# A change to a kernel

A Trainium2 kernel in Tile for eight cores. Each change is traced through the code before it is run; then its result is given, and at the end why.

## The inputs

From the reference program:

~~~python
D_MODEL = 2048
BATCH = 1
SEQ = 512
DEPTH = 1
N_META = 16
EPS = 1e-6
MLA_HEADS = 16
Q_LORA = 512
KV_LORA = 512
QK_NOPE = 128
QK_ROPE = 64
V_HEAD = 128
ROPE_THETA = 10000.0
Q_BLOCK = 128
SSM_WIDTH = 1024
SSM_GROUP = 16
SSM_GROUPS = SSM_WIDTH // SSM_GROUP
SSM_STATE = 64
DT_MIN = 1e-3
DT_MAX = 1e-1
N_BRANCH = 2
D_FF = -(-8 * D_MODEL // (3 * 256)) * 256
OFF_Q = Q_LORA
OFF_KV = OFF_Q + KV_LORA
OFF_KR = OFF_KV + QK_ROPE
OFF_U = OFF_KR + SSM_WIDTH
IN_WIDTH = OFF_U + N_BRANCH * D_MODEL
kernel_name = "hybrid_mla_s5_gated_block"
~~~

## The kernel

This version passes the check below. Parts that the changes do not touch are left out, as marked.

~~~python
import math
import numpy as np
import concourse.bass as bass
from concourse import mybir
AF = mybir.ActivationFunctionType
ALU = mybir.AluOpType
AX = mybir.AxisListType
BF = mybir.dt.bfloat16
HF = mybir.dt.float16
F32 = mybir.dt.float32
ALL = ("core_a", "core_b", "hbm")
GROUPS = [list(range(8))]
D = 2048
T = 528
NT = 512
NM = 16
EPS = 1e-6
OFF_KR = 1024
OFF_U = 1088
OFF_G = 2112
FF = 704
NC = 132
INV2PI = 0.15915494309189535
TWOPI = 6.283185
MAGIC = 12582912.0
NEG = -1.0e30
# ... lines 27 to 48 left out
class Arena:
    def __init__(self, pool, limit):
        self.pool, self.limit, self.used = pool, limit, []
    def __call__(self, name, shape, dtype, life):
# ... lines 53 to 63 left out
        return self.pool.tile(shape, dtype, name=name, tag=name, offset=off)
def _host_tables():
    half = 32
    freqs = (10000.0 ** (-np.arange(half, dtype=np.float32) / half)).astype(np.float32)
    ang = np.arange(T, dtype=np.float32)[:, None] * freqs[None, :]
    c, s = np.cos(ang).T, np.sin(ang).T
    cos = np.concatenate([c, c, c, c], 0)
    sin = np.concatenate([-s, s, -s, s], 0)
    return np.concatenate([cos, sin], 1).astype(np.float16)
ORDERED = {mybir.EngineType.PE, mybir.EngineType.DVE, mybir.EngineType.Activation, mybir.EngineType.Pool}
def kernel(tc, ins, outs):
    with tc.manual_schedule(engines=ORDERED):
        _body(tc, ins, outs)
def _body(tc, ins, outs):
    nc = tc.nc
    out = outs[0]
    V, S, G, PE = nc.vector, nc.scalar, nc.gpsimd, nc.tensor
    pid = nc.partition_id()
    streams = [0]
    def gather(dst, src, pattern="R p f -> S p R f"):
        streams[0] += 1
        with tc.collective(replica_groups=GROUPS, shared_outs=[dst], sems=1, stream=f"s{streams[0] % 4}") as cc:
            (recv,) = cc.sems
            inc = cc.remote_dma_broadcast_einops(dst, src, remote_sem=recv, repeat=pattern)
            cc.wait_inc(recv, inc, acquire=[dst])
    def after(dma, inst):
        tc.add_manual_dep(dma.ins, inst.ins.name,
                          mybir.DependencyInfo(mybir.DependencyClass.Sync, mybir.DependencyReason.DATA), reason="order of loads")
    with tc.sbuf_pool(name="sb", bufs=1) as pool, tc.psum_pool(name="pp", bufs=1) as pp:
        al = Arena(pool, 207 * 1024)
        def P1(name="ps", dtype=F32, w=512):
            return pp.tile([128, w], dtype, tag="ps", bufs=4, name=name)
        def P2(name="ps2"):
            return pp.tile([128, 1024], F32, tag="ps2", bufs=2, name=name)
# ... lines 98 to 102 left out
        V.memset(identf[:], 0.0)
        xm = al("xm", [128, D], BF, (0, 0))
        V.memset(xm[:], 0.0)
        warm = al("warm", [128, 512], BF, (0, 0))
        G.memset(warm[:], 0.0)
# ... lines 108 to 112 left out
        cst = al("cst", [128, 4], F32, (0, 99))
        for i, v in enumerate([EPS, -0.5 * math.log(192.0), 0.25 * TWOPI]):
            V.memset(cst[:, i:i + 1], v)
        c_eps, c_sc, c_q = cst[:, 0:1], cst[:, 1:2], cst[:, 2:3]
        w_in = ins["w_in"]
        xq = [al(f"xq{q}", [128, 4, 512], BF, (0, 0)) for q in range(4)]
        wqkv = [al(f"wqkv{q}", [128, 4, 128], BF, (0, 0)) for q in range(4)]
        def load_x(q):
            nc.sync.dma_start(out=xq[q][:], in_=ins["x"][0, :, 512 * q:512 * q + 512].rearrange("(i p) c -> p i c", p=128))
        def load_w(q):
            nc.sync.dma_start(out=wqkv[q][:], in_=w_in[0, 512 * q:512 * q + 512, bass.ds(pid * 128, 128)].rearrange("(k p) c -> p k c", p=128))
        for f, q in ((load_x, 0), (load_x, 1), (load_w, 0), (load_x, 2), (load_w, 1), (load_x, 3), (load_w, 2), (load_w, 3)):
            f(q)
        ms = al("ms", [128, 256], BF, (0, 0))
        nc.scalar.dma_start(out=ms[:], in_=ins["meta_tokens"][:, :].rearrange("t (s c) -> (t s) c", s=8))
        nc.scalar.dma_start(out=gm[0:16, :], in_=ins["norm_mix"][0, :].rearrange("(k p) -> k p", p=128))
        nc.scalar.dma_start(out=gm[16:20, :], in_=ins["norm_q"][0, :].rearrange("(k p) -> k p", p=128))
        nc.scalar.dma_start(out=gm[20:24, :], in_=ins["norm_kv"][0, :].rearrange("(k p) -> k p", p=128))
        nc.scalar.dma_start(out=xm[0:NM, :], in_=ins["meta_tokens"][:, :])
        S.preload_act_table_set("natural_log_exp_and_others")
        ropetab = nc.inline_tensor(_host_tables(), name="ropetab")
        ropek = al("ropek", [128, 2, 66], HF, (0, 3))
        for a in range(2):
            nc.sync.dma_start(out=ropek[:, a, :], in_=ropetab[:, bass.ds(pid * 66 + a * T, 66)])
        wkr = al("wkr", [128, 16, 64], BF, (0, 2))
        nc.sync.dma_start(out=wkr[:], in_=w_in[0, :, OFF_KR:OFF_U].rearrange("(k p) c -> p k c", p=128))
        L4 = (0, 4)
        lre = al("lre", [128, 4], BF, L4)
        lim = al("lim", [128, 4], BF, L4)
        lst = al("lst", [128, 4], BF, L4)
        for g2 in range(2):
            rows = slice(64 * g2, 64 * g2 + 64)
            nc.sync.dma_start(out=lre[rows, :], in_=ins["ssm_lambda_re"][0].rearrange("(j g) n -> g n j", g=2)[g2])
            nc.sync.dma_start(out=lim[rows, :], in_=ins["ssm_lambda_im"][0].rearrange("(j g) n -> g n j", g=2)[g2])
            nc.sync.dma_start(out=lst[rows, :], in_=ins["ssm_log_step"][0].rearrange("(j g) -> g j", g=2)[g2:g2 + 1].to_broadcast([64, 4]))
        wu = al("wu", [128, 16, 128], BF, (0, 2))
        for z in range(2):
            nc.sync.dma_start(out=wu[:, 8 * z:8 * z + 8], in_=w_in[0, 1024 * z:1024 * z + 1024, bass.ds(pid * 128 + OFF_U, 128)].rearrange("(k p) c -> p k c", p=128))
        wg = al("wg", [128, 2, 16, 256], BF, (0, 4))
        def load_g(b, z):
            return nc.sync.dma_start(out=wg[:, b, 8 * z:8 * z + 8], in_=w_in[0, 1024 * z:1024 * z + 1024, bass.ds(pid * 256 + OFF_G + b * D, 256)].rearrange("(k p) c -> p k c", p=128))
        load_g(0, 0)
        load_g(0, 1)
        wq = al("wq", [128, 4, 384], BF, (0, 3))
        bre = al("bre", [128, 4, 16], BF, L4)
        bim = al("bim", [128, 4, 16], BF, L4)
        cn = [al(f"cn{i}", [128, 2, 64], BF, L4) for i in range(2)]
        dbf = al("dbf", [128, 4], BF, L4)
        rope = al("rope", [128, 2, NT], HF, (0, 3))
        rope_d = lambda: nc.sync.dma_start(out=rope[:], in_=ropetab[:].rearrange("p (a t) -> p a t", a=2)[:, :, NM:T])
        selm = al("selm", [128, 16], F32, (0, 1))
        V.memset(selm[:], 1.0)
        G.affine_select(out=selm[:], in_=selm[:], compare_op=ALU.is_ge, fill=0.0, base=0, pattern=[[-8, 16]], channel_multiplier=1)
        G.affine_select(out=selm[:], in_=selm[:], compare_op=ALU.is_ge, fill=0.0, base=7, pattern=[[8, 16]], channel_multiplier=-1)
# ... lines 167 to 170 left out
        gmb = al("gmb", [128, 16], BF, (0, 2))
# ... lines 172 to 179 left out
        wqg = []
        def lat_mm(k):
            for c in range(2):
                PE.matmul(lat_ps[:, 512 * c:512 * c + 264], lhsT=wqg[k // 4][:, k % 4, :], rhs=xT[:, k, 264 * c:264 * c + 264],
                          start=(k == 0), stop=(k == 15))
        def square(q, i):
            S.activation(junk[:], xq[q][:, i, :], AF.Square, accum_out=ss[:, i, q:q + 1])
        mylat = al("mylat", [128, T + 76], HF, (0, 1))
        G.memset(mylat[:, T + 10:T + 76], 0.0)
        identh = al("identh", [128, 128], HF, (0, 3))
        V.tensor_copy(identh[:], ident[:])
        sst = al("sst", [128, 5], F32, (0, 1))
        V.memset(sst[:], 1.0)
        tri = al("tri", [128, 128], BF, (0, 4))
        Wr = al("Wr", [128, 4, 7, 32], BF, L4)
        Wi = al("Wi", [128, 4, 7, 32], BF, L4)
        ctr = al("ctr", [128, 4, 32], BF, L4)
        cti = al("cti", [128, 4, 32], BF, L4)
        qr = al("qr", [128, 2, NT], HF, (0, 4))
        vv = al("vv", [128, 5, 256], BF, (0, 4))
        pw = al("pw", [128, 8], F32, L4)
        cio = al("cio", [128, NC + 4], F32, L4)
        ioi = al("ioi", [128, NC], mybir.dt.int32, L4)
        G.memset(tri[:], 0.0)
        G.affine_select(out=tri[:], in_=tri[:], compare_op=ALU.is_ge, fill=NEG, base=0,
                        pattern=[[-1, 128]], channel_multiplier=1)
        for t in (ctr, cti):
            G.memset(t[:], 0.0)
        G.memset(vv[:, 0, :], 0.0)
        for i, v in enumerate((1, 2, 3, 4, 3, 2, 1)):
            G.memset(pw[:, i:i + 1], float(v))
        G.iota(ioi[:], pattern=[[1, NC]], base=1, channel_multiplier=0)
        G.tensor_copy(cio[:, 0:NC], ioi[:])
        for k in range(16):
            q, kk = divmod(k, 4)
            tp = P1("tp", BF, 1024)
            for i in range(4):
                PE.transpose(tp[:, 128 * i:128 * i + 128], xq[q][:, i, 128 * kk:128 * kk + 128], ident[:])
            if kk == 0:
                for i in range(4 if q == 3 else 3):
                    square(q, i)
                if q == 0:
                    S.activation(junk[:, 0:256], ms[:], AF.Square, accum_out=ssm[:])
            V.tensor_copy(xT[:, k, NM:T], tp[:, 0:NT])
            if k == 0:
                gps_ = P1("gmps", BF, 1024)
                PE.transpose(gps_[:, 0:128], gm[:], ident[:])
                V.tensor_copy(gmb[:], gps_[:, 0:16])
                V.tensor_copy(gmf[:], gps_[:, 0:24])
                V.tensor_copy(glatf[:], gmf[:, bass.ds(pid + 16, 1)])
            if k == 1:
                tm_ = P1("tpm", BF, 1024)
                for m in range(16):
                    PE.transpose(tm_[:, NM * m:NM * m + NM], xm[:, 128 * m:128 * m + 128], ident[:, 0:NM])
                V.tensor_copy(xT[:, :, 0:NM], tm_[:, 0:256].rearrange("p (k t) -> p k t", k=16))
            if kk == 0:
                t = al(f"wqg{q}", [128, 4, 128], HF, (0, 0))
                (V if q == 3 else G).tensor_tensor(t[:], wqkv[q][:], gmb[:, 4 * q:4 * q + 4].unsqueeze(2).to_broadcast([128, 4, 128]), ALU.mult)
                wqg.append(t)
                if q < 3:
                    G.memset((Wr, Wi, qr)[q][:], 0.0)
            if kk == 1 and q < 3:
                V.scalar_tensor_tensor(junk2[:], xq[q][:, 3, :], 1.0, xq[q][:, 3, :], ALU.mult, ALU.mult, accum_out=ss[:, 3, q:q + 1])
            if k == 12:
# ... lines 244 to 246 left out
            if k == 13:
                V.tensor_reduce(sst[:, 1:5], ss[:], AX.X, ALU.add)
                lnt = al("lnt", [128, 5], F32, (0, 1))
                rbt = al("rbt", [128, 5], F32, (0, 1))
                rb2t = al("rb2t", [128, 5], F32, (0, 3))
                S.activation(lnt[:], sst[:], AF.Ln, bias=c_eps, scale=1.0 / D)
                S.activation(rbt[:], lnt[:], AF.Exp, scale=-0.5)
                S.activation(rb2t[:], lnt[:], AF.Exp, scale=-1.0)
            if k >= 3:
                lat_mm(k - 3)
        lat_mm(13)
        ebm, eb = P1("ebm"), P1("eb")
        PE.matmul(ebm[:, 0:NM], lhsT=rbt[:, 0:1].to_broadcast([128, 128]), rhs=identf[:, 0:NM], start=True, stop=True)
        for i in range(4):
            PE.matmul(eb[:, 128 * i:128 * i + 128], lhsT=rbt[:, i + 1:i + 2].to_broadcast([128, 128]), rhs=identf[:], start=True, stop=True)
        lat_mm(14)
        lat_mm(15)
        def two(ap):
            return ap.rearrange("p (c n) -> p c n", c=2)
        def tiny(name, w=4):
            return al(name, [128, w], F32, L4)
        lr, li, st = tiny("lr"), tiny("li"), tiny("st")
        lrs, ph, kk_, tau, tau4 = tiny("lrs"), tiny("ph"), tiny("kk"), tiny("tau"), tiny("tau4")
        tm, lm, mg = tiny("tm", 28), tiny("lm", 28), tiny("mg", 28)
        cs, rn = tiny("cs", 56), tiny("rn", 56)
        rn4 = tiny("rn4")
        rb = al("rb", [128, T], F32, (1, 4))
        latsq = al("latsq", [128, T], BF, (1, 1))
        latv = two(lat_ps[:])[:, :, 0:264]
        def hT_on(E, k):
            if E is S:
                S.activation(hT[:, k, :], xT[:, k, :], AF.Copy, scale=gmf[:, k:k + 1])
            else:
                V.tensor_scalar(hT[:, k, :], xT[:, k, :], gmf[:, k:k + 1], None, ALU.mult)
        def m7():
            return pw[:, 0:7].unsqueeze(1).to_broadcast([128, 4, 7])
        def v4(ap, b):
            return ap.rearrange("p (j m) -> p j m", j=4)
        def bc(ap, m):
            return ap.unsqueeze(2).to_broadcast([128, 4, m])
        den, t1, t2, nr = tiny("den"), tiny("t1"), tiny("t2"), tiny("nr")
        df = tiny("df")
        chain1 = [
            lambda: V.tensor_copy(lr[:], lre[:]),
            lambda: V.tensor_copy(li[:], lim[:]),
            lambda: V.tensor_tensor(lrs[:], lr[:], st[:], ALU.mult),
            lambda: V.tensor_tensor(ph[:], li[:], st[:], ALU.mult),
            lambda: V.tensor_tensor(v4(lm[:], 7), bc(lrs[:], 7), m7(), ALU.mult),
            lambda: V.tensor_scalar(kk_[:], ph[:], INV2PI, MAGIC, ALU.mult, ALU.add),
        ]
        chain2 = [
            lambda: V.tensor_scalar(kk_[:], kk_[:], MAGIC, None, ALU.subtract),
        ] + [
            (lambda c=c: V.scalar_tensor_tensor(ph[:], kk_[:], -c, ph[:], ALU.mult, ALU.add))
            for c in (6.28125, 1.9340515136718750e-03, 1.2556659146887157e-06)
        ] + [
            lambda: V.tensor_scalar(tau[:], ph[:], INV2PI, None, ALU.mult),
            lambda: V.tensor_scalar(tau4[:], tau[:], 4.0, None, ALU.mult),
            lambda: V.tensor_scalar(rn4[:], tau4[:], MAGIC, None, ALU.add),
            lambda: V.tensor_scalar(rn4[:], rn4[:], MAGIC, None, ALU.subtract),
            lambda: V.tensor_tensor(tau4[:], tau4[:], rn4[:], ALU.subtract),
        ]
        def chain3():
            V.tensor_tensor(v4(tm[:], 7), bc(tau[:], 7), m7(), ALU.mult)
            V.tensor_scalar(cs[:, 0:28], tm[:], 0.25, None, ALU.add)
            V.tensor_copy(cs[:, 28:56], tm[:])
            V.tensor_scalar(rn[:], cs[:], MAGIC, None, ALU.add)
            V.tensor_scalar(rn[:], rn[:], MAGIC, None, ALU.subtract)
            V.tensor_tensor(cs[:], cs[:], rn[:], ALU.subtract)
            V.reciprocal(den[:], den[:])
        def weave(chain, ks):
            ks = list(ks)
            while chain or ks:
                if chain:
                    chain.pop(0)()
                if ks:
                    hT_on(V, ks.pop(0))
        S.activation(st[:], lst[:], AF.Exp)
        hT_on(S, 0)
        hT_on(S, 1)
        S.activation(rb[:, 0:NM], ebm[:, 0:NM], AF.Copy)
        S.activation(rb[:, NM:264], eb[:, 0:248], AF.Copy)
        S.activation(rb[:, 264:T], eb[:, 248:512], AF.Copy)
        S.activation(two(latsq[:]), latv, AF.Square)
        wkg = al("wkg", [128, 16, 128], HF, (1, 2))
        for E, sl in ((V, slice(0, 8)), (G, slice(8, 16))):
            E.tensor_tensor(wkg[:, sl, 0:64], wkr[:, sl], gmb[:, sl].unsqueeze(2).to_broadcast([128, 8, 64]), ALU.mult)
        weave(chain1[:2], [15, 14])
        V.tensor_copy(wkg[:, :, 96:128], wkg[:, :, 0:32])
        G.tensor_copy(wkg[:, :, 64:96], wkg[:, :, 32:64])
        G.tensor_tensor(den[:], lr[:], lr[:], ALU.mult)
        G.tensor_tensor(t1[:], li[:], li[:], ALU.mult)
        G.tensor_tensor(den[:], den[:], t1[:], ALU.add)
        weave(chain1[2:], [13, 12])
        chain2.pop(0)()
        chain2.pop(0)()
        kr_ps = P1("krps")
        u_ps = P2("ups")
        order = [0, 1, 15, 14, 13, 12, 2, 11, 10, 3, 9, 8, 4, 5, 6, 7]
        def u_mm(n):
            k = order[n]
            for c in range(2):
                PE.matmul(u_ps[:, 512 * c:512 * c + 264], lhsT=wu[:, k, :], rhs=hT[:, k, 264 * c:264 * c + 264],
                          start=(n == 0), stop=(n == 15))
        for k in range(16):
            PE.matmul(kr_ps[:, 0:66], lhsT=wkg[:, k, :], rhs=xT[:, k, bass.ds(pid * 66, 66)], start=(k == 0), stop=(k == 15))
            if k % 2 and k < 12:
                u_mm(k // 2)
        ka = al("ka", [64, 66], F32, (1, 3))
        kb = al("kb", [64, 66], F32, (1, 3))
        V.scalar_tensor_tensor(mylat[:, 0:264], lat_ps[:, 0:264], glatf[:, 0:1], rb[:, 0:264], ALU.mult, ALU.mult)
        V.scalar_tensor_tensor(mylat[:, 264:T], lat_ps[:, 512:776], glatf[:, 0:1], rb[:, 264:T], ALU.mult, ALU.mult)
        V.tensor_tensor(ka[:], kr_ps[0:64, 0:66], ropek[0:64, 0, :], ALU.mult)
        V.tensor_tensor(kb[:], kr_ps[64:128, 0:66], ropek[64:128, 1, :], ALU.mult)
        CH = [(0, 128)] + [(NM + 128 * i, NM + 128 * i + 128) for i in range(4)]
        st_ps = P1("stps")
        for c, (a, b) in enumerate(CH):
            PE.matmul(st_ps[:, c:c + 1], lhsT=latsq[:, a:b], rhs=ones[:, 0:1], start=True, stop=True)
        V.tensor_tensor(ka[:], ka[:], kb[:], ALU.add)
        mst = mylat[:, T:T + 10].bitcast(BF).rearrange("p (c z) -> p c z", z=2)
        V.tensor_copy(mst[:, :, 0], st_ps[:, 0:5])
        V.tensor_tensor(mylat[0:64, T + 10:T + 76], ka[:], rb[0:64, bass.ds(pid * 66, 66)], ALU.mult)
        mylat_i = V.tensor_tensor(mst[:, :, 1], st_ps[:, 0:5], mst[:, :, 0], ALU.subtract)
        lat = al("lat", [128, 8, T + 76], HF, (1, 3))
        gather(lat[:], mylat[:])
        S.activation(mg[:], lm[:], AF.Exp)
        for k in range(2, 8):
            hT_on(S, k)
        weave(chain2, [11, 10, 9, 8])
        for n in range(6, 16):
            u_mm(n)
        wqs = al("wqs", [128, 4, 128], BF, (0, 3))
        wqp = al("wqp", [128, 4, 128], BF, (0, 3))
        d = nc.sync.dma_start(out=wq[:], in_=ins["w_q_up"][0].rearrange("(k p) c -> p k c", p=128))
        after(d, mylat_i)
        wkv = al("wkv", [128, 4, 512], BF, (1, 3))
        d = nc.sync.dma_start(out=wkv[:], in_=ins["w_kv_up"][0].rearrange("(k p) c -> p k c", p=128))
        after(d, mylat_i)
        for g2 in range(2):
            rows = slice(64 * g2, 64 * g2 + 64)
            after(nc.sync.dma_start(out=bre[rows], in_=ins["ssm_b_re"][0].rearrange("(j g) n p -> g n j p", g=2)[g2]), mylat_i)
            after(nc.sync.dma_start(out=bim[rows], in_=ins["ssm_b_im"][0].rearrange("(j g) n p -> g n j p", g=2)[g2]), mylat_i)
        for i, n in enumerate(("ssm_c_re", "ssm_c_im")):
            for dup in range(2):
                after(nc.sync.dma_start(out=cn[i][:, dup, :], in_=ins[n][0].rearrange("g p n -> (g p) n")), mylat_i)
        for t in range(4):
            after(nc.sync.dma_start(out=dbf[32 * t:32 * t + 32, :], in_=ins["ssm_d"][0].rearrange("(j g) p -> (g p) j", g=2)), mylat_i)
        after(rope_d(), mylat_i)
        for b, z in ((1, 0), (1, 1)):
            after(load_g(b, z), mylat_i)
        wgu = [al(f"wgu{c}", [128, 4, 2 * FF], BF, ((4, 4, 5, 5)[c], 7)) for c in range(4)]
        def load_ffn(c, dep):
            t = wgu[c]
            rows = slice(512 * c, 512 * c + 512)
            g_, u_ = ins["w_ffn_gate"][0, rows, :], ins["w_ffn_up"][0, rows, :]
            for o, src in ((t[:, :, 0:FF], g_), (t[:, :, FF:FF + 64], u_[:, 640:704]), (t[:, :, FF + 64:2 * FF], u_[:, 0:640])):
                d = nc.sync.dma_start(out=o, in_=src.rearrange("(k p) c -> p k c", p=128))
                after(d, dep)
        krope = al("krope", [128, 8, 66], HF, (2, 4))
        krf = krope[:].rearrange("p r t -> p (r t)")
        uT = al("uT", [128, T], BF, (2, 4))
        U = al("U", [128, 4, NC], BF, (2, 4))
        EC = al("EC", [128, 4 * NC], BF, (1, 4))
        ES = al("ES", [128, 4 * NC], BF, (1, 4))
# ... lines 411 to 414 left out
        def s5_tables():
            V.tensor_tensor(v4(tha[:], NC), tau4[:].unsqueeze(2).to_broadcast([128, 4, NC]),
                            cio[:, 0:NC].unsqueeze(1).to_broadcast([128, 4, NC]), ALU.mult)
            for rr, a in ((rnc, 0.25), (rns, 0.0)):
                V.tensor_scalar(rr[:], tha[:], a, MAGIC, ALU.add, ALU.add)
                V.scalar_tensor_tensor(rr[:], rr[:], MAGIC, tha[:], ALU.subtract, ALU.subtract)
            chain3()
            V.tensor_copy(rho[:], v4(mg[:], 7)[:, :, 3:4].to_broadcast([128, 4, NC]))
            V.memset(rho[:, :, 0:1], 0.0)
        def s5_sin():
            S.activation(EC[:], rnc[:], AF.Sin, scale=-TWOPI, bias=c_q)
            S.activation(ES[:], rns[:], AF.Sin, scale=-TWOPI)
            S.activation(cs[:], cs[:], AF.Sin, scale=TWOPI)
            S.preload_act_table_set("natural_log_exp_and_others")
        ar, ai = tiny("ar", 28), tiny("ai", 28)
        cfr, cfi = tiny("cfr"), tiny("cfi")
        bbr, bbi = al("bbr", [128, 4, 16], F32, L4), al("bbi", [128, 4, 16], F32, L4)
        u1, u2 = al("u1", [128, 4, 16], F32, L4), al("u2", [128, 4, 16], F32, L4)
        u3, u4 = al("u3", [128, 4, 16], F32, L4), al("u4", [128, 4, 16], F32, L4)
        x1, x2 = al("x1", [128, 4, 3, 16], F32, (1, 4)), al("x2", [128, 4, 3, 16], F32, (1, 4))
        x3, x4 = al("x3", [128, 4, 3, 16], F32, (1, 4)), al("x4", [128, 4, 3, 16], F32, (1, 4))
# ... lines 436 to 439 left out
        Mt = al("Mt", [128, 4, 128], BF, (1, 4))
        Wt = al("Wt", [128, 2, 4, 128], BF, (1, 4))
        def s5_b():
            G.tensor_copy(df[:], dbf[:])
            G.tensor_tensor(ar[:], mg[:], cs[:, 0:28], ALU.mult)
            G.tensor_tensor(ai[:], mg[:], cs[:, 28:56], ALU.mult)
            a1r, a1i = v4(ar[:], 7)[:, :, 0], v4(ai[:], 7)[:, :, 0]
            G.tensor_scalar(nr[:], a1r, -1.0, None, ALU.add)
            G.tensor_tensor(t1[:], nr[:], lr[:], ALU.mult)
            G.tensor_tensor(t2[:], a1i, li[:], ALU.mult)
            G.tensor_tensor(cfr[:], t1[:], t2[:], ALU.add)
            G.tensor_tensor(cfr[:], cfr[:], den[:], ALU.mult)
            G.tensor_tensor(t1[:], a1i, lr[:], ALU.mult)
            G.tensor_tensor(t2[:], nr[:], li[:], ALU.mult)
            G.tensor_tensor(cfi[:], t1[:], t2[:], ALU.subtract)
            G.tensor_tensor(cfi[:], cfi[:], den[:], ALU.mult)
            G.tensor_tensor(u1[:], bc(cfr[:], 16), bre[:], ALU.mult)
            G.tensor_tensor(u2[:], bc(cfi[:], 16), bim[:], ALU.mult)
            G.tensor_tensor(u3[:], bc(cfr[:], 16), bim[:], ALU.mult)
            G.tensor_tensor(u4[:], bc(cfi[:], 16), bre[:], ALU.mult)
            G.tensor_tensor(bbr[:], u1[:], u2[:], ALU.subtract)
            G.tensor_tensor(bbi[:], u3[:], u4[:], ALU.add)
            arb = v4(ar[:], 7)[:, :, 4:7].unsqueeze(3).to_broadcast([128, 4, 3, 16])
            aib = v4(ai[:], 7)[:, :, 4:7].unsqueeze(3).to_broadcast([128, 4, 3, 16])
            br3 = bbr[:].unsqueeze(2).to_broadcast([128, 4, 3, 16])
            bi3 = bbi[:].unsqueeze(2).to_broadcast([128, 4, 3, 16])
            G.tensor_tensor(x1[:], arb, br3, ALU.mult)
            G.tensor_tensor(x2[:], aib, bi3, ALU.mult)
            G.tensor_tensor(x3[:], arb, bi3, ALU.mult)
            G.tensor_tensor(x4[:], aib, br3, ALU.mult)
            for g2 in range(2):
                rows, cols = slice(64 * g2, 64 * g2 + 64), slice(16 * g2, 16 * g2 + 16)
                G.tensor_tensor(Wr[rows, :, 0:3, cols], x1[rows], x2[rows], ALU.subtract)
                G.tensor_copy(Wr[rows, :, 3, cols], bbr[rows])
                G.tensor_tensor(Wi[rows, :, 0:3, cols], x3[rows], x4[rows], ALU.add)
                G.tensor_copy(Wi[rows, :, 3, cols], bbi[rows])
        def s5_c():
            arb = v4(ar[:], 7)[:, :, 0:4].unsqueeze(3).to_broadcast([128, 4, 4, 32])
            aib = v4(ai[:], 7)[:, :, 0:4].unsqueeze(3).to_broadcast([128, 4, 4, 32])
            cr4 = ctr[:].unsqueeze(2).to_broadcast([128, 4, 4, 32])
            ci4 = cti[:].unsqueeze(2).to_broadcast([128, 4, 4, 32])
            G.tensor_tensor(y1[:], arb, cr4, ALU.mult)
            G.tensor_tensor(y2[:], aib, ci4, ALU.mult)
            G.tensor_tensor(y3[:], arb, ci4, ALU.mult)
            G.tensor_tensor(y4[:], aib, cr4, ALU.mult)
            G.tensor_tensor(Vr[:], y1[:], y2[:], ALU.add)
            G.tensor_tensor(Vi[:], y3[:], y4[:], ALU.subtract)
        def s5_ct():
            for i, ct in enumerate((ctr, cti)):
                tp = P1("ctp", BF, 1024)
                PE.transpose(tp[:, 0:128], cn[i][:].rearrange("p a n -> p (a n)"), ident[:])
                for g2 in range(2):
                    rows = slice(64 * g2, 64 * g2 + 64)
                    V.tensor_scalar(ct[rows, :, 16 * g2:16 * g2 + 16],
                                    tp[rows, 0:128].rearrange("p (j c) -> p j c", j=4)[:, :, 16 * g2:16 * g2 + 16],
                                    1.0 if i == 0 else -1.0, None, ALU.mult)
        def s5_wt():
            for i, w in enumerate((Wr, Wi)):
                tp = P1("wtp", BF, 1024)
                for j in range(4):
                    PE.transpose(tp[:, 128 * j:128 * j + 128], w[:, j, 0:4, :].rearrange("p i c -> p (i c)"), ident[:])
                S.activation(Wt[:, i].rearrange("p j c -> p (j c)"), tp[:, 0:512], AF.Copy)
        mpsl = []
        def s5_mt_mm():
            mps = P1("mps")
            mpsl.append(mps)
            for j in range(4):
                for t in range(4):
                    o = mps[:, 128 * j + 32 * t:128 * j + 32 * t + 32]
                    PE.matmul(o, lhsT=Wr[:, j, 3 - t:7 - t, :], rhs=ctr[:, j, :], start=True, stop=False)
                    PE.matmul(o, lhsT=Wi[:, j, 3 - t:7 - t, :], rhs=cti[:, j, :], start=False, stop=True)
        def s5_mt():
            mps = mpsl[0]
            for j in range(4):
                V.scalar_tensor_tensor(Mt[:, j, :], ident[:], df[:, j:j + 1], mps[:, 128 * j:128 * j + 128], ALU.mult, ALU.add)
        LS = (3, 4)
# ... lines 516 to 520 left out
        def s5_inject():
            for i, dst in enumerate((wrb, wib)):
                ps = P2("wps2")
                for j in range(4):
                    o = 512 * (j // 2) + NC * (j % 2)
                    PE.matmul(ps[:, o:o + NC], lhsT=Wt[:, i, j, :], rhs=U[:, j, :], start=True, stop=True)
                S.activation(two(dst[:]), two(ps[:])[:, :, 0:264], AF.Copy)
        def scan_a2():
            V.tensor_tensor(wr2[:], sa[:], sb[:], ALU.add)
            V.tensor_tensor(wi2[:], sc[:], sd[:], ALU.subtract)
        def scan_a():
            V.tensor_tensor(sa[:], wrb[:], EC[:], ALU.mult)
            V.tensor_tensor(sb[:], wib[:], ES[:], ALU.mult)
            V.tensor_tensor(sc[:], wib[:], EC[:], ALU.mult)
            V.tensor_tensor(sd[:], wrb[:], ES[:], ALU.mult)
        def scan_b(i):
            rf_ = rho[:].rearrange("p j c -> p (j c)")
            V.tensor_tensor_scan((wrb, wib)[i][:], rf_, (wr2, wi2)[i][:], 0.0, ALU.mult, ALU.add)
        def scan_c():
            V.tensor_tensor(sa[:], wrb[:], EC[:], ALU.mult)
            V.tensor_tensor(sb[:], wib[:], ES[:], ALU.mult)
            V.tensor_tensor(sc[:], wrb[:], ES[:], ALU.mult)
            V.tensor_tensor(sd[:], wib[:], EC[:], ALU.mult)
            V.tensor_tensor(Xr[:].rearrange("p j c -> p (j c)"), sa[:], sb[:], ALU.subtract)
            V.tensor_tensor(Xi[:].rearrange("p j c -> p (j c)"), sc[:], sd[:], ALU.add)
# ... lines 546 to 548 left out
        def s5_y():
            y_ps = P1("yps")
            for j in range(4):
                o = y_ps[:, 128 * j:128 * j + 128]
                PE.matmul(o, lhsT=Mt[:, j, :], rhs=U[:, j, 4:NC], start=True, stop=False)
                PE.matmul(o, lhsT=Vr[:, j].rearrange("p t c -> p (t c)"), rhs=Xr[:, j, 3:NC - 1], start=False, stop=False)
                PE.matmul(o, lhsT=Vi[:, j].rearrange("p t c -> p (t c)"), rhs=Xi[:, j, 3:NC - 1], start=False, stop=True)
            return y_ps
        def s5_out(y_ps):
            S.activation(gy[:], y_ps[:], AF.Gelu_apprx_tanh)
            for j in range(4):
                for t in range(4):
                    E = (G, V, S, V)[t]
                    r = (E.copy if E is S else E.tensor_copy)(yT[32 * j:32 * j + 32, :].rearrange("p (c t) -> p c t", t=4)[:, :, t],
                                      gy[32 * t:32 * t + 32, 128 * j:128 * j + 128])
            gather(yag[:], yT[:])
            return r
# ... lines 566 to 568 left out
        def gate(n):
            bj, part_ = divmod(n, 2)
            b, j = divmod(bj, 2)
            if part_ == 0:
                gate_ps[bj] = P1("gps")
            ps = gate_ps[bj]
            for k in range(8 * part_, 8 * part_ + 8):
                PE.matmul(ps[:], lhsT=wg[:, b, k, 128 * j:128 * j + 128], rhs=hT[:, k, NM:T], start=(k == 0), stop=(k == 15))
        def gate_out(bj):
            gate_n.append(V.tensor_tensor(zg[:, bj, :], gate_ps[bj][:], rb[:, NM:T], ALU.mult))
        rq = al("rq", [128, NT], HF, (3, 3))
# ... lines 580 to 583 left out
        SS = al("SS", [128, 2, 5], F32, (3, 3))
# ... lines 585 to 588 left out
        VT = CH
        def up_q(lhs):
            ps = P1("qps")
            for k in range(4):
                PE.matmul(ps[:], lhsT=lhs(k), rhs=lat[:, k, NM:T], start=(k == 0), stop=(k == 3))
            return ps
# ... lines 595 to 621 left out
        def s5_u():
          for j in range(4):
            for t in range(4):
                (S.copy if t < 3 else G.tensor_copy)(U[32 * t:32 * t + 32, j, :], uT[32 * j:32 * j + 32, :].rearrange("p (c t) -> p c t", t=4)[:, :, t])
# ... lines 626 to 665 left out
        PT = [al(f"PT{h}", [128, 5, NT], BF, (3, 4)) for h in range(2)]
        Pts = {}
        def score(t):
            h, i = divmod(t, 4)
            W = 144 + 128 * i
            nb = i + 2
            sps = P2("sps")
            qsl = slice(128 * i, 128 * i + 128)
            for a, b in [(0, min(W, 512)), (512, W)]:
                if a >= b:
                    continue
                PE.matmul(sps[:, a:b], lhsT=qn[:, h, qsl], rhs=kn[:, h, a:b], start=True, stop=False)
                PE.matmul(sps[:, a:b], lhsT=qr[:, h, qsl], rhs=krf[:, a:b], start=False, stop=False)
                m0 = 16 + 128 * i
                x, y = max(a, m0), b
                PE.matmul(sps[:, x:y], lhsT=ident[:], rhs=tri[:, x - m0:y - m0], start=False, stop=True)
            Pt = al(f"P{t}", [128, W], BF, (3, 4))
            mx = al(f"mx{h}{i}", [128, 1], F32, (3, 4))
            V.tensor_reduce(mx[:], sps[:, 0:W], AX.X, ALU.max, negate=True)
            sm = al(f"sm{h}{i}", [128, 1], F32, (3, 4))
            S.activation(Pt[:, 0:W], sps[:, 0:W], AF.Exp, bias=mx[:, 0:1], accum_out=sm[:, 0:1])
            Pts[t] = (Pt, sm, W)
        def norm(t):
            Pt, sm, W = Pts[t]
            V.reciprocal(sm[:], sm[:])
            return V.tensor_scalar(Pt[:, 0:W], Pt[:, 0:W], sm[:, 0:1], None, ALU.mult)
        def trans(t, E="S"):
            h, i = divmod(t, 4)
            nb = i + 2
            tp = P1("ptp", BF, 1024)
            for b in range(nb):
                a, z = CH[b]
                PE.transpose(tp[:, 128 * b:128 * b + 128], Pts[t][0][:, a:z], ident[:])
            dst = PT[h][:, 0:nb, 128 * i:128 * i + 128]
            src = tp[:, 0:nb * 128].rearrange("p (b q) -> p b q", b=nb)
            if E == "S":
                S.activation(dst, src, AF.Copy)
            else:
                V.tensor_copy(dst, src)
        def pv(h):
            ops = P1("ops")
            for b in range(5):
                q0 = 128 * max(b - 1, 0)
                PE.matmul(ops[:, q0:NT], lhsT=vv[:, b, 128 * h:128 * h + 128], rhs=PT[h][:, b, q0:NT], start=(b == 0), stop=(b == 4))
            mine = al(f"attnm{h}", [128, NT], BF, (3, 4))
            r = S.activation(mine[:], ops[:], AF.Copy)
            gather(attn[h][:], mine[:])
            return r
# ... lines 714 to 739 left out
        scan_a()
        trans(0)
        trans(1)
        score(2)
        score(3)
# ... lines 745 to 747 left out
        norm(3)
        gate_out(1)
        load_ffn(0, gate_n[0])
        load_ffn(1, gate_n[0])
        scan_b(0)
        scan_b(1)
        trans(2)
        trans(3)
        s5_mt_mm()
        score(4)
        pv(0)
        score(5)
        gate(4)
        norm(4)
        norm(5)
        scan_c()
        trans(4)
        trans(5)
        score(6)
        score(7)
        s5_mt()
        gate(5)
        gate_out(2)
        norm(6)
        norm(7)
        y_ps = s5_y()
        s5_out(y_ps)
        trans(6)
        trans(7)
        pv(1)
        gate(6)
        gate(7)
        gate_out(3)
        tz = al("tz", [128, 4, NT], BF, (5, 5))
        tz_i = S.activation(tz[:], zg[:], AF.Tanh, scale=0.5)
        V.tensor_scalar(tz[:, 0:2, :], tz[:, 0:2, :], 0.5, 0.5, ALU.mult, ALU.add)
        V.tensor_scalar(tz[:, 2:4, :], tz[:, 2:4, :], 0.25, 0.25, ALU.mult, ALU.add)
        HT = NT // 2
        def ht(s):
            return slice(HT * s, HT * s + HT)
        def jj(ap):
            return ap.rearrange("p (j t) -> p j t", j=2)
        mix = [al(f"mix{s}", [128, 8, 2, HT], BF, (5, 6)) for s in range(2)]
        def proj(s):
# ... lines 792 to 856 left out
        def rstd2(s):
            rps = P1("rps")
            for a in range(2):
                PE.matmul(rps[:, 0:HT], lhsT=ones[0:8, :], rhs=part2[s][:, HT * a:HT * a + HT], start=(a == 0), stop=(a == 1))
            S.activation(rff[s][:], rps[:, 0:HT], AF.Ln, bias=c_eps, scale=1.0 / D)
            S.activation(rff[s][:], rff[s][:], AF.Exp, scale=-0.5)
# ... lines 863 to 873 left out
        def ffmm(ps, c, s, width=128):
            for r in range(8):
                for j in range(2):
                    k = 2 * r + j
                    PE.matmul(ps, lhsT=wgu[k // 4][:, k % 4, c:c + 128], rhs=h2ag[s][:, r, j, :], start=(k == 0), stop=(k == 15))
# ... lines 879 to 886 left out
        SLOT = {0: ("a", 0), 1: ("a", 1), 2: ("b", 0), 3: ("b", 1), 4: ("c", 0)}
# ... lines 888 to 917 left out
        def merge5(s):
            t, m = ffag[(5, s)]
            for two_ in range(2):
                G.tensor_copy(m[64 * two_:64 * two_ + 64], t[:].rearrange("p (r two) t -> p two r t", two=2)[:, two_])
# ... lines 922 to 995 left out
~~~

## The check

Each version is built for the chip and then run in the instruction-level simulator with its race detector on. The run must end, and the outputs must be finite and agree with the reference within bounds. A version can fail by a data race, a semaphore race, a deadlock, NaN or inf, wrong values, a read of memory that it has not written, or a refusal by the build. The simulator fills memory that was never written with NaN and refuses most reads of bytes that still belong to an earlier tile. Tile gives a tile its slot at its first write; tiles of one tag take their slots in the order in which the code first writes them, while other ready work may be reordered; a deadlock over slots is found when the kernel is built. The race detector takes semaphore waits and drains, with what follows from them, as order. Queue order serves between TensorE's matmuls and transposes, except in the row-tile case below; on another engine it does not order a compute instruction's write after an earlier compute instruction's read, whatever the distance. It also counts as data races, when nothing orders them, two engines on one PSUM bank and 32-partition quadrant, reads included; two matmuls from different row tiles of one tiling mode into one bank and quadrant; and two Pool instructions in which different Q7 cores both read or both write the same 16 partitions, the cores being counted from each operand's start partition. A wait on an engine's compute instruction covers its earlier compute instructions. Most reads of SBUF or PSUM bytes last written under another tensor's name are refused, padding included.

## Change 1, to the kernel above

~~~diff
--- before.py
+++ after.py
@@ -121,21 +121,16 @@
             nc.sync.dma_start(out=xq[q][:], in_=ins["x"][0, :, 512 * q:512 * q + 512].rearrange("(i p) c -> p i c", p=128))
         def load_w(q):
             nc.sync.dma_start(out=wqkv[q][:], in_=w_in[0, 512 * q:512 * q + 512, bass.ds(pid * 128, 128)].rearrange("(k p) c -> p k c", p=128))
-        for f, q in ((load_x, 0), (load_x, 1), (load_w, 0), (load_x, 2), (load_w, 1), (load_x, 3), (load_w, 2), (load_w, 3)):
+        for f, q in ((load_x, 0), (load_x, 1), (load_w, 0), (load_w, 1), (load_x, 2), (load_x, 3), (load_w, 2), (load_w, 3)):
             f(q)
-        ms = al("ms", [128, 256], BF, (0, 0))
-        nc.scalar.dma_start(out=ms[:], in_=ins["meta_tokens"][:, :].rearrange("t (s c) -> (t s) c", s=8))
+        nc.scalar.dma_start(out=xm[0:NM, :], in_=ins["meta_tokens"][:, :])
         nc.scalar.dma_start(out=gm[0:16, :], in_=ins["norm_mix"][0, :].rearrange("(k p) -> k p", p=128))
         nc.scalar.dma_start(out=gm[16:20, :], in_=ins["norm_q"][0, :].rearrange("(k p) -> k p", p=128))
         nc.scalar.dma_start(out=gm[20:24, :], in_=ins["norm_kv"][0, :].rearrange("(k p) -> k p", p=128))
-        nc.scalar.dma_start(out=xm[0:NM, :], in_=ins["meta_tokens"][:, :])
+        ms = al("ms", [128, 256], BF, (0, 0))
+        nc.scalar.dma_start(out=ms[:], in_=ins["meta_tokens"][:, :].rearrange("t (s c) -> (t s) c", s=8))
         S.preload_act_table_set("natural_log_exp_and_others")
         ropetab = nc.inline_tensor(_host_tables(), name="ropetab")
-        ropek = al("ropek", [128, 2, 66], HF, (0, 3))
-        for a in range(2):
-            nc.sync.dma_start(out=ropek[:, a, :], in_=ropetab[:, bass.ds(pid * 66 + a * T, 66)])
-        wkr = al("wkr", [128, 16, 64], BF, (0, 2))
-        nc.sync.dma_start(out=wkr[:], in_=w_in[0, :, OFF_KR:OFF_U].rearrange("(k p) c -> p k c", p=128))
         L4 = (0, 4)
         lre = al("lre", [128, 4], BF, L4)
         lim = al("lim", [128, 4], BF, L4)
@@ -145,6 +140,11 @@
             nc.sync.dma_start(out=lre[rows, :], in_=ins["ssm_lambda_re"][0].rearrange("(j g) n -> g n j", g=2)[g2])
             nc.sync.dma_start(out=lim[rows, :], in_=ins["ssm_lambda_im"][0].rearrange("(j g) n -> g n j", g=2)[g2])
             nc.sync.dma_start(out=lst[rows, :], in_=ins["ssm_log_step"][0].rearrange("(j g) -> g j", g=2)[g2:g2 + 1].to_broadcast([64, 4]))
+        ropek = al("ropek", [128, 2, 66], HF, (0, 3))
+        for a in range(2):
+            nc.sync.dma_start(out=ropek[:, a, :], in_=ropetab[:, bass.ds(pid * 66 + a * T, 66)])
+        wkr = al("wkr", [128, 16, 64], BF, (0, 2))
+        nc.sync.dma_start(out=wkr[:], in_=w_in[0, :, OFF_KR:OFF_U].rearrange("(k p) c -> p k c", p=128))
         wu = al("wu", [128, 16, 128], BF, (0, 2))
         for z in range(2):
             nc.sync.dma_start(out=wu[:, 8 * z:8 * z + 8], in_=w_in[0, 1024 * z:1024 * z + 1024, bass.ds(pid * 128 + OFF_U, 128)].rearrange("(k p) c -> p k c", p=128))
@@ -200,12 +200,63 @@
         pw = al("pw", [128, 8], F32, L4)
         cio = al("cio", [128, NC + 4], F32, L4)
         ioi = al("ioi", [128, NC], mybir.dt.int32, L4)
+        def two(ap):
+            return ap.rearrange("p (c n) -> p c n", c=2)
+        def tiny(name, w=4):
+            return al(name, [128, w], F32, L4)
+        lr, li, st = tiny("lr"), tiny("li"), tiny("st")
+        lrs, ph, kk_, tau, tau4 = tiny("lrs"), tiny("ph"), tiny("kk"), tiny("tau"), tiny("tau4")
+        tm, lm, mg = tiny("tm", 28), tiny("lm", 28), tiny("mg", 28)
+        cs, rn = tiny("cs", 56), tiny("rn", 56)
+        rn4 = tiny("rn4")
+        rb = al("rb", [128, T], F32, (1, 4))
+        latsq = al("latsq", [128, T], BF, (1, 1))
+        def v4(ap, b):
+            return ap.rearrange("p (j m) -> p j m", j=4)
+        def bc(ap, m):
+            return ap.unsqueeze(2).to_broadcast([128, 4, m])
+        den, t1, t2, nr = tiny("den"), tiny("t1"), tiny("t2"), tiny("nr")
+        df = tiny("df")
+        def scale_w(q):
+            t = al(f"wqg{q}", [128, 4, 128], HF, (0, 0))
+            (V if q == 3 else G).tensor_tensor(t[:], wqkv[q][:], gmb[:, 4 * q:4 * q + 4].unsqueeze(2).to_broadcast([128, 4, 128]), ALU.mult)
+            wqg.append(t)
+        def s5_chain():
+            m7 = pw[:, 0:7].unsqueeze(1).to_broadcast([128, 4, 7])
+            S.activation(st[:], lst[:], AF.Exp)
+            G.tensor_copy(lr[:], lre[:])
+            G.tensor_copy(li[:], lim[:])
+            G.tensor_tensor(ph[:], li[:], st[:], ALU.mult)
+            G.tensor_tensor(lrs[:], lr[:], st[:], ALU.mult)
+            G.tensor_scalar(kk_[:], ph[:], INV2PI, MAGIC, ALU.mult, ALU.add)
+            G.tensor_tensor(v4(lm[:], 7), bc(lrs[:], 7), m7, ALU.mult)
+            G.tensor_scalar(kk_[:], kk_[:], MAGIC, None, ALU.subtract)
+            for c in (6.28125, 1.9340515136718750e-03, 1.2556659146887157e-06):
+                G.tensor_scalar(t1[:], kk_[:], -c, None, ALU.mult)
+                G.tensor_tensor(ph[:], t1[:], ph[:], ALU.add)
+            G.tensor_scalar(tau[:], ph[:], INV2PI, None, ALU.mult)
+            G.tensor_scalar(tau4[:], tau[:], 4.0, None, ALU.mult)
+            G.tensor_tensor(v4(tm[:], 7), bc(tau[:], 7), m7, ALU.mult)
+            G.tensor_scalar(rn4[:], tau4[:], MAGIC, None, ALU.add)
+            G.tensor_scalar(cs[:, 0:28], tm[:], 0.25, None, ALU.add)
+            G.tensor_scalar(rn4[:], rn4[:], MAGIC, None, ALU.subtract)
+            G.tensor_copy(cs[:, 28:56], tm[:])
+            G.tensor_tensor(tau4[:], tau4[:], rn4[:], ALU.subtract)
+            G.tensor_scalar(rn[:], cs[:], MAGIC, None, ALU.add)
+            G.tensor_scalar(rn[:], rn[:], MAGIC, None, ALU.subtract)
+            G.tensor_tensor(cs[:], cs[:], rn[:], ALU.subtract)
+            G.tensor_tensor(den[:], lr[:], lr[:], ALU.mult)
+            G.tensor_tensor(t1[:], li[:], li[:], ALU.mult)
+            G.tensor_tensor(den[:], den[:], t1[:], ALU.add)
+            G.memset(qr[:], 0.0)
         G.memset(tri[:], 0.0)
         G.affine_select(out=tri[:], in_=tri[:], compare_op=ALU.is_ge, fill=NEG, base=0,
                         pattern=[[-1, 128]], channel_multiplier=1)
         for t in (ctr, cti):
             G.memset(t[:], 0.0)
         G.memset(vv[:, 0, :], 0.0)
+        for t in (Wr, Wi):
+            G.memset(t[:], 0.0)
         for i, v in enumerate((1, 2, 3, 4, 3, 2, 1)):
             G.memset(pw[:, i:i + 1], float(v))
         G.iota(ioi[:], pattern=[[1, NC]], base=1, channel_multiplier=0)
@@ -221,7 +272,7 @@
                 if q == 0:
                     S.activation(junk[:, 0:256], ms[:], AF.Square, accum_out=ssm[:])
             V.tensor_copy(xT[:, k, NM:T], tp[:, 0:NT])
-            if k == 0:
+            if k == 1:
                 gps_ = P1("gmps", BF, 1024)
                 PE.transpose(gps_[:, 0:128], gm[:], ident[:])
                 V.tensor_copy(gmb[:], gps_[:, 0:16])
@@ -232,12 +283,12 @@
                 for m in range(16):
                     PE.transpose(tm_[:, NM * m:NM * m + NM], xm[:, 128 * m:128 * m + 128], ident[:, 0:NM])
                 V.tensor_copy(xT[:, :, 0:NM], tm_[:, 0:256].rearrange("p (k t) -> p k t", k=16))
-            if kk == 0:
-                t = al(f"wqg{q}", [128, 4, 128], HF, (0, 0))
-                (V if q == 3 else G).tensor_tensor(t[:], wqkv[q][:], gmb[:, 4 * q:4 * q + 4].unsqueeze(2).to_broadcast([128, 4, 128]), ALU.mult)
-                wqg.append(t)
-                if q < 3:
-                    G.memset((Wr, Wi, qr)[q][:], 0.0)
+            if kk == 0 and q:
+                scale_w(q)
+            if k == 1:
+                scale_w(0)
+            if k == 9:
+                s5_chain()
             if kk == 1 and q < 3:
                 V.scalar_tensor_tensor(junk2[:], xq[q][:, 3, :], 1.0, xq[q][:, 3, :], ALU.mult, ALU.mult, accum_out=ss[:, 3, q:q + 1])
             if k == 12:
@@ -261,67 +312,12 @@
             PE.matmul(eb[:, 128 * i:128 * i + 128], lhsT=rbt[:, i + 1:i + 2].to_broadcast([128, 128]), rhs=identf[:], start=True, stop=True)
         lat_mm(14)
         lat_mm(15)
-        def two(ap):
-            return ap.rearrange("p (c n) -> p c n", c=2)
-        def tiny(name, w=4):
-            return al(name, [128, w], F32, L4)
-        lr, li, st = tiny("lr"), tiny("li"), tiny("st")
-        lrs, ph, kk_, tau, tau4 = tiny("lrs"), tiny("ph"), tiny("kk"), tiny("tau"), tiny("tau4")
-        tm, lm, mg = tiny("tm", 28), tiny("lm", 28), tiny("mg", 28)
-        cs, rn = tiny("cs", 56), tiny("rn", 56)
-        rn4 = tiny("rn4")
-        rb = al("rb", [128, T], F32, (1, 4))
-        latsq = al("latsq", [128, T], BF, (1, 1))
         latv = two(lat_ps[:])[:, :, 0:264]
         def hT_on(E, k):
             if E is S:
                 S.activation(hT[:, k, :], xT[:, k, :], AF.Copy, scale=gmf[:, k:k + 1])
             else:
                 V.tensor_scalar(hT[:, k, :], xT[:, k, :], gmf[:, k:k + 1], None, ALU.mult)
-        def m7():
-            return pw[:, 0:7].unsqueeze(1).to_broadcast([128, 4, 7])
-        def v4(ap, b):
-            return ap.rearrange("p (j m) -> p j m", j=4)
-        def bc(ap, m):
-            return ap.unsqueeze(2).to_broadcast([128, 4, m])
-        den, t1, t2, nr = tiny("den"), tiny("t1"), tiny("t2"), tiny("nr")
-        df = tiny("df")
-        chain1 = [
-            lambda: V.tensor_copy(lr[:], lre[:]),
-            lambda: V.tensor_copy(li[:], lim[:]),
-            lambda: V.tensor_tensor(lrs[:], lr[:], st[:], ALU.mult),
-            lambda: V.tensor_tensor(ph[:], li[:], st[:], ALU.mult),
-            lambda: V.tensor_tensor(v4(lm[:], 7), bc(lrs[:], 7), m7(), ALU.mult),
-            lambda: V.tensor_scalar(kk_[:], ph[:], INV2PI, MAGIC, ALU.mult, ALU.add),
-        ]
-        chain2 = [
-            lambda: V.tensor_scalar(kk_[:], kk_[:], MAGIC, None, ALU.subtract),
-        ] + [
-            (lambda c=c: V.scalar_tensor_tensor(ph[:], kk_[:], -c, ph[:], ALU.mult, ALU.add))
-            for c in (6.28125, 1.9340515136718750e-03, 1.2556659146887157e-06)
-        ] + [
-            lambda: V.tensor_scalar(tau[:], ph[:], INV2PI, None, ALU.mult),
-            lambda: V.tensor_scalar(tau4[:], tau[:], 4.0, None, ALU.mult),
-            lambda: V.tensor_scalar(rn4[:], tau4[:], MAGIC, None, ALU.add),
-            lambda: V.tensor_scalar(rn4[:], rn4[:], MAGIC, None, ALU.subtract),
-            lambda: V.tensor_tensor(tau4[:], tau4[:], rn4[:], ALU.subtract),
-        ]
-        def chain3():
-            V.tensor_tensor(v4(tm[:], 7), bc(tau[:], 7), m7(), ALU.mult)
-            V.tensor_scalar(cs[:, 0:28], tm[:], 0.25, None, ALU.add)
-            V.tensor_copy(cs[:, 28:56], tm[:])
-            V.tensor_scalar(rn[:], cs[:], MAGIC, None, ALU.add)
-            V.tensor_scalar(rn[:], rn[:], MAGIC, None, ALU.subtract)
-            V.tensor_tensor(cs[:], cs[:], rn[:], ALU.subtract)
-            V.reciprocal(den[:], den[:])
-        def weave(chain, ks):
-            ks = list(ks)
-            while chain or ks:
-                if chain:
-                    chain.pop(0)()
-                if ks:
-                    hT_on(V, ks.pop(0))
-        S.activation(st[:], lst[:], AF.Exp)
         hT_on(S, 0)
         hT_on(S, 1)
         S.activation(rb[:, 0:NM], ebm[:, 0:NM], AF.Copy)
@@ -329,20 +325,14 @@
         S.activation(rb[:, 264:T], eb[:, 248:512], AF.Copy)
         S.activation(two(latsq[:]), latv, AF.Square)
         wkg = al("wkg", [128, 16, 128], HF, (1, 2))
-        for E, sl in ((V, slice(0, 8)), (G, slice(8, 16))):
-            E.tensor_tensor(wkg[:, sl, 0:64], wkr[:, sl], gmb[:, sl].unsqueeze(2).to_broadcast([128, 8, 64]), ALU.mult)
-        weave(chain1[:2], [15, 14])
+        V.tensor_tensor(wkg[:, :, 0:64], wkr[:], gmb[:].unsqueeze(2).to_broadcast([128, 16, 64]), ALU.mult)
         V.tensor_copy(wkg[:, :, 96:128], wkg[:, :, 0:32])
-        G.tensor_copy(wkg[:, :, 64:96], wkg[:, :, 32:64])
-        G.tensor_tensor(den[:], lr[:], lr[:], ALU.mult)
-        G.tensor_tensor(t1[:], li[:], li[:], ALU.mult)
-        G.tensor_tensor(den[:], den[:], t1[:], ALU.add)
-        weave(chain1[2:], [13, 12])
-        chain2.pop(0)()
-        chain2.pop(0)()
+        V.tensor_copy(wkg[:, :, 64:96], wkg[:, :, 32:64])
+        for k in (15, 14, 13):
+            hT_on(V, k)
         kr_ps = P1("krps")
         u_ps = P2("ups")
-        order = [0, 1, 15, 14, 13, 12, 2, 11, 10, 3, 9, 8, 4, 5, 6, 7]
+        order = [0, 1, 15, 14, 13, 12, 2, 11, 10, 3, 4, 5, 9, 8, 6, 7]
         def u_mm(n):
             k = order[n]
             for c in range(2):
@@ -350,12 +340,14 @@
                           start=(n == 0), stop=(n == 15))
         for k in range(16):
             PE.matmul(kr_ps[:, 0:66], lhsT=wkg[:, k, :], rhs=xT[:, k, bass.ds(pid * 66, 66)], start=(k == 0), stop=(k == 15))
-            if k % 2 and k < 12:
+            if k % 2 and k < 10:
                 u_mm(k // 2)
         ka = al("ka", [64, 66], F32, (1, 3))
         kb = al("kb", [64, 66], F32, (1, 3))
         V.scalar_tensor_tensor(mylat[:, 0:264], lat_ps[:, 0:264], glatf[:, 0:1], rb[:, 0:264], ALU.mult, ALU.mult)
         V.scalar_tensor_tensor(mylat[:, 264:T], lat_ps[:, 512:776], glatf[:, 0:1], rb[:, 264:T], ALU.mult, ALU.mult)
+        for k in (12, 11, 10):
+            hT_on(V, k)
         V.tensor_tensor(ka[:], kr_ps[0:64, 0:66], ropek[0:64, 0, :], ALU.mult)
         V.tensor_tensor(kb[:], kr_ps[64:128, 0:66], ropek[64:128, 1, :], ALU.mult)
         CH = [(0, 128)] + [(NM + 128 * i, NM + 128 * i + 128) for i in range(4)]
@@ -372,20 +364,21 @@
         S.activation(mg[:], lm[:], AF.Exp)
         for k in range(2, 8):
             hT_on(S, k)
-        weave(chain2, [11, 10, 9, 8])
-        for n in range(6, 16):
+        hT_on(V, 9)
+        hT_on(V, 8)
+        for n in range(5, 16):
             u_mm(n)
         wqs = al("wqs", [128, 4, 128], BF, (0, 3))
         wqp = al("wqp", [128, 4, 128], BF, (0, 3))
+        for g2 in range(2):
+            rows = slice(64 * g2, 64 * g2 + 64)
+            after(nc.sync.dma_start(out=bre[rows], in_=ins["ssm_b_re"][0].rearrange("(j g) n p -> g n j p", g=2)[g2]), mylat_i)
+            after(nc.sync.dma_start(out=bim[rows], in_=ins["ssm_b_im"][0].rearrange("(j g) n p -> g n j p", g=2)[g2]), mylat_i)
         d = nc.sync.dma_start(out=wq[:], in_=ins["w_q_up"][0].rearrange("(k p) c -> p k c", p=128))
         after(d, mylat_i)
         wkv = al("wkv", [128, 4, 512], BF, (1, 3))
         d = nc.sync.dma_start(out=wkv[:], in_=ins["w_kv_up"][0].rearrange("(k p) c -> p k c", p=128))
         after(d, mylat_i)
-        for g2 in range(2):
-            rows = slice(64 * g2, 64 * g2 + 64)
-            after(nc.sync.dma_start(out=bre[rows], in_=ins["ssm_b_re"][0].rearrange("(j g) n p -> g n j p", g=2)[g2]), mylat_i)
-            after(nc.sync.dma_start(out=bim[rows], in_=ins["ssm_b_im"][0].rearrange("(j g) n p -> g n j p", g=2)[g2]), mylat_i)
         for i, n in enumerate(("ssm_c_re", "ssm_c_im")):
             for dup in range(2):
                 after(nc.sync.dma_start(out=cn[i][:, dup, :], in_=ins[n][0].rearrange("g p n -> (g p) n")), mylat_i)
@@ -418,13 +411,13 @@
             for rr, a in ((rnc, 0.25), (rns, 0.0)):
                 V.tensor_scalar(rr[:], tha[:], a, MAGIC, ALU.add, ALU.add)
                 V.scalar_tensor_tensor(rr[:], rr[:], MAGIC, tha[:], ALU.subtract, ALU.subtract)
-            chain3()
             V.tensor_copy(rho[:], v4(mg[:], 7)[:, :, 3:4].to_broadcast([128, 4, NC]))
             V.memset(rho[:, :, 0:1], 0.0)
+            V.reciprocal(den[:], den[:])
         def s5_sin():
+            S.activation(cs[:], cs[:], AF.Sin, scale=TWOPI)
             S.activation(EC[:], rnc[:], AF.Sin, scale=-TWOPI, bias=c_q)
             S.activation(ES[:], rns[:], AF.Sin, scale=-TWOPI)
-            S.activation(cs[:], cs[:], AF.Sin, scale=TWOPI)
             S.preload_act_table_set("natural_log_exp_and_others")
         ar, ai = tiny("ar", 28), tiny("ai", 28)
         cfr, cfi = tiny("cfr"), tiny("cfi")
@@ -440,7 +433,6 @@
         Mt = al("Mt", [128, 4, 128], BF, (1, 4))
         Wt = al("Wt", [128, 2, 4, 128], BF, (1, 4))
         def s5_b():
-            G.tensor_copy(df[:], dbf[:])
             G.tensor_tensor(ar[:], mg[:], cs[:, 0:28], ALU.mult)
             G.tensor_tensor(ai[:], mg[:], cs[:, 28:56], ALU.mult)
             a1r, a1i = v4(ar[:], 7)[:, :, 0], v4(ai[:], 7)[:, :, 0]
@@ -478,6 +470,7 @@
             aib = v4(ai[:], 7)[:, :, 0:4].unsqueeze(3).to_broadcast([128, 4, 4, 32])
             cr4 = ctr[:].unsqueeze(2).to_broadcast([128, 4, 4, 32])
             ci4 = cti[:].unsqueeze(2).to_broadcast([128, 4, 4, 32])
+            G.tensor_copy(df[:], dbf[:])
             G.tensor_tensor(y1[:], arb, cr4, ALU.mult)
             G.tensor_tensor(y2[:], aib, ci4, ALU.mult)
             G.tensor_tensor(y3[:], arb, ci4, ALU.mult)
@@ -754,6 +747,7 @@
         trans(2)
         trans(3)
         s5_mt_mm()
+        s5_mt()
         score(4)
         pv(0)
         score(5)
@@ -765,15 +759,14 @@
         trans(5)
         score(6)
         score(7)
-        s5_mt()
         gate(5)
-        gate_out(2)
         norm(6)
         norm(7)
+        gate_out(2)
+        trans(6)
+        trans(7)
         y_ps = s5_y()
         s5_out(y_ps)
-        trans(6)
-        trans(7)
         pv(1)
         gate(6)
         gate(7)
~~~

### Trace

1. Hunks in order.
 - Load order of `load_x`/`load_w`, and of `ms`, `xm`, `gm`. The `ropek` and `wkr` loads move after `lre`/`lim`/`lst`.
 - The `tiny` tiles, `rb`, `latsq`, `two`, `v4`, `bc` are declared before the k loop. `scale_w` and `s5_chain` are new. The `Wr`/`Wi` memsets move ahead of the loop, and the `qr` memset moves to the end of `s5_chain`.
 - The `gm` transpose moves from k = 0 to k = 1. `scale_w(0)` runs at k = 1, `scale_w(q)` at k = 4, 8, 12, and `s5_chain()` at k = 9.
 - `chain1`, `chain2`, `chain3`, `weave` and `m7` are removed.
 - `wkg` is now built by V alone. `hT_on(V, ...)`, `order` and the split of `u_mm` change.
 - The `bre`/`bim` loads precede `wq`/`wkv`.
 - `V.reciprocal(den)` moves to the end of `s5_tables`. The Sin of `cs` comes first in `s5_sin`. The `df` copy goes from `s5_b` to `s5_c`.
 - `s5_mt()` comes right after `s5_mt_mm()`. `gate_out(2)` follows `norm(7)`, and `trans(6)`, `trans(7)` precede `s5_y`.

2. Loads. Each still writes the same tile from the same source. `xm` is cleared by `V.memset(xm[:], 0.0)` before the DMA into `xm[0:NM, :]`, which overlaps those bytes, so Tile orders the two. No load gained a dependency on compute, and the `after(..., mylat_i)` pairs keep theirs. Only timing changes.

3. Is `gmb` written before every reader? At k = 1 the transpose, `V.tensor_copy(gmb[:], gps_[:, 0:16])` and `gmf`, `glatf` come before `scale_w(0)`, which reads `gmb[:, 0:4]`. At k = 4, 8, 12 `scale_w(1..3)` append in order. `wqg` is therefore [0, 1, 2, 3]. `lat_mm(0)` runs at k = 3 with `wqg[0]` present; `lat_mm(4)` at k = 7 uses `wqg[1]`, appended at k = 4; `lat_mm(12)` at k = 15 uses `wqg[3]`. At k = 0 `kk == 0 and q` is false, so nothing is scaled early.

4. Tag `ps` (4 slots) around k = 1. First writes are tp(0), tp(1), gmps, tpm, then tp(2). The V copies that free tp(0) and tp(1) stand before those of gmps and tpm. PE waits for V only on tiles whose V readers stand earlier in V's order, and those wait only on earlier PE work. No cycle forms.

5. `s5_chain` inputs. `pw` columns 0 to 6 are filled by `G.memset(pw[:, i:i + 1], float(v))` before the loop, and `m7` reads exactly `pw[:, 0:7]`. `lre`, `lim` and `lst` are filled by DMAs on both 64-row halves. `st` is written by `S.activation(st[:], lst[:], AF.Exp)` before Pool reads it. Every Pool operand is in SBUF and starts at partition 0, so different Q7 cores never handle the same 16 partitions. The skill's rule that GpSimd has no PSUM access is kept.

6. Does the arithmetic agree? The old step was `(kk_ * -c) + ph`. The new one writes `t1 = -c * kk_`, then `ph = t1 + ph`; storing the product as fp32 adds at most one fp32 rounding. `kk_` has `MAGIC` subtracted first, as before. `tau`, `tau4`, `rn4`, `tm`, `cs`, `rn` follow the old formulas: `cs[:, 0:28]` gets `tm + 0.25`, `cs[:, 28:56]` gets `tm`, and both are reduced to [-0.5, 0.5]. `den` is lr² + li², inverted later by V. The values agree.

7. The loop over three constants reuses `t1` on Pool: trip 2's `G.tensor_scalar(t1[:], kk_[:], ...)` overwrites what trip 1's `G.tensor_tensor(ph[:], t1[:], ph[:], ALU.add)` reads, with no read-after-write in between. Is that write after read unordered? Queue order does not serve for the detector. Both accesses go through the same Tile tile, though, and Tile tracks write-after-read as well as read-after-write and emits the waits; `manual_schedule` fixes order and the kernel writes no wait by hand for this pair. The instruction order here is the dataflow order, so a wait on the earlier Pool instruction can be met. It remains the most exposed new access. The later `t1 = li * li` comes behind `tau`, which had to wait for the last `ph`.

8. Engine waits around k = 9. S reaches the Exp of `lst` after the squares issued at k = 8, and needs only a DMA. Pool waits on S, and Pool's earlier `scale_w(2)` at k = 8 already stands ahead, so `lat_mm(8)` at k = 11 is not behind the chain. V's `scale_w(3)` does not use Pool. Nothing S or V does in the loop waits for the chain. No deadlock.

9. Early declaration of `rb` (1, 4) and `latsq` (1, 1). These may share bytes with (0, 0) tiles such as `wqg`, whose first writes come after the `al` call in code. A slot is taken at first write, however, and `rb`'s is `S.activation(rb[:, 0:NM], ...)` after the loop and after `lat_mm(15)`. `latsq` follows it. Both lie behind the last uses of the (0, 0) tiles shown. The set of tiles and lifetimes is unchanged, only the placement order; `__call__` is partly left out, so a total cannot be formed.

10. `wkg`: V writes columns 0:64 of all 16 k, then 96:128 from 0:32 and 64:96 from 32:64. All 128 columns are covered before the `kr_ps` matmuls.

11. `u_mm` by hand. In the kr loop k = 1, 3, 5, 7, 9 gives n = 0 to 4, hence k values 0, 1, 15, 14, 13: S wrote 0 and 1, V wrote 15, 14, 13 beforehand. The rest, `range(5, 16)`, gives 12, 2, 11, 10, 3, 4, 5, 9, 8, 6, 7. All sixteen appear once, with `start` at n = 0 and `stop` at n = 15. V issues 12, 11, 10 after the two `mylat` operations, which wait for `lat_ps` and `rb`, both independent of `u_mm(5)`. `ka` waits for `kr_ps`, complete before `u_mm(5)`. V's 9, 8 and S's 2 to 7 stand before the second loop. No cycle.

12. `den` and `cs` later. Pool's `s5_b` reads both; `cs` needs the Sin from `s5_sin`, which now depends on Pool's chain rather than `chain3`. The reciprocal stays inside `s5_tables`, so its place relative to `s5_b` is as near as before. The calls are in left-out lines, but `s5_b` already needed the `den` that `chain3` inverted there.

13. `df` in `s5_c`: is it written before the earlier `s5_mt`? The call of `s5_c` is not printed. `Vr` and `Vi` have only `s5_c` as printed writer, and `s5_y` reads them. From `norm(3)` to `s5_y()` the printed lines are contiguous and contain no `s5_c`. Its call must therefore stand before `norm(3)`, ahead of `s5_mt_mm()`. `df` is written first.

14. `s5_mt()` early: V reads `mps` with one PSUM input, after PE's `s5_mt_mm`. `mps` is freed sooner, which only relieves tag `ps`. PE's earlier `trans(3)` depends on `norm(3)`, which V has already issued.

15. Tail order of tag `ps`: mps, ops(0), gps2, ptp4, ptp5, ptp6, ptp7, yps, ops(1), gps3. With four slots ptp7 can need gps2's slot; `gate_out(2)` stands before `trans(6)` and needs only `gate(5)` and V's `norm(6)`, `norm(7)`, which rest on `score(6)`, `score(7)`. yps can need ptp4's slot, whose S copy is already issued. S copies ptp6 and ptp7 before `s5_out`'s Gelu, matching PE's order. The order of the gathers, `yag` then `attn[1]`, is unchanged.

16. Weighing: no certain fault was found. The riskiest new access is the repeated `t1` write on Pool after the preceding read, closed by Tile's tracking of write-after-read on `t1`; next comes the moved `df` copy, closed by `s5_y` needing `s5_c`. A residual risk lies in unseen calls and arena placement. The forecast is that the version passes.

Verdict before the run: it passes the check (chance of passing: 83 in 100).

### Result

The version passed the check.

## Why change 1 passed

A near version read memory that it had not written, or went out of bounds:

~~~text
concourse.bass_interp.WorkerFailure: Worker process crashed during simulation: 1 (exit code 1), 2 (exit code 1), 3 (exit code 1), 4 (exit code 1), 5 (exit code 1), 6 (exit code 1), 7 (exit code 1), 8 (exit code 1)
Worker 1 raised RuntimeError: Attempt to read data for sbuf tensor hT_196 (id: 41) accessed memory that's potentially conflicting with
- xq3_134 (line 64, id: 16)
(The other workers' errors are in this exception's `raised`, and on stderr.)
~~~

From that version to this one:

~~~diff
--- before.py
+++ after.py
@@ -341,5 +341,5 @@
         for k in range(16):
             PE.matmul(kr_ps[:, 0:66], lhsT=wkg[:, k, :], rhs=xT[:, k, bass.ds(pid * 66, 66)], start=(k == 0), stop=(k == 15))
-            if k % 2 and k < 12:
+            if k % 2 and k < 10:
                 u_mm(k // 2)
         ka = al("ka", [64, 66], F32, (1, 3))
@@ -367,5 +367,5 @@
         hT_on(V, 9)
         hT_on(V, 8)
-        for n in range(6, 16):
+        for n in range(5, 16):
             u_mm(n)
         wqs = al("wqs", [128, 4, 128], BF, (0, 3))
~~~

The place most easily broken is the new interleaving of `u_mm` with the k loop, because the change also moves the V writes of `hT`. Of V's writes, after the change, only `for k in (15, 14, 13): hT_on(V, k)` stands before that loop; `for k in (12, 11, 10)` comes after the two `mylat` writes. With `order = [0, 1, 15, 14, 13, 12, 2, ...]`, `u_mm(5)` reads `hT[:, 12, :]`.

The line that keeps it right is `if k % 2 and k < 10`: k = 1, 3, 5, 7, 9 gives n = 0 to 4, hence `hT` slices 0, 1, 15, 14, 13, all written by then. `for n in range(5, 16)` issues the rest after every `hT_on`.

The near version had `k < 12`, so k = 11 called `u_mm(5)` before slice 12 was written in code order. Tile records dependencies in the order the code writes, so that read waits for no later write. The message fits: a read of `hT` met bytes still belonging to `xq3`, which `hT` evidently shares (its own `al` call is not printed). It does not name the slice, but it is 12: the two differing lines move only `u_mm(5)`, and with that call moved the version passes.

On a chip. No chip run of this version is shown, and a pass in the simulator leaves that open.

The trace in hindsight. The forecast was right. Step 11 decided it: n = 0 to 4 gives slices 0, 1, 15, 14, 13, and 12 is read only after its write; the recount agrees. It showed coverage and engine cycles, without saying that an early read would meet `xq3`'s bytes.

Step 15 holds: the printed calls give its list in that order, and with four slots ptp7 comes four tiles after gps2 and yps four after ptp4, so each can need that slot, whose reader is issued earlier.

Steps 9, 12 and 13 rested on left-out lines. The pass settles those doubts and step 7's `t1` reuse for the simulator only.

To carry over. When matmuls are interleaved into an earlier loop and the writes of their operand slices move, list per trip which slice is read and check that its write stands earlier in the code.
